# A change to a kernel

A Trainium2 kernel in raw Bass. Each change is traced through the code before it is run; then its result is given, and at the end why.

## The inputs

From the reference program:

~~~python
D_MODEL = 2048
BATCH = 1
SEQ = 256
DEPTH = 2
PLE_DIM = 256
EPS = 1e-6
RW_HEAD_DIM = 64
RW_WIDTH = D_MODEL // 4
RW_HEADS = RW_WIDTH // RW_HEAD_DIM
RW_DECAY_RANK = 32
RW_AAA_RANK = 32
RW_GATE_RANK = 96
RW_LN_EPS = 64e-5
RW_COLS = 3 * RW_WIDTH + RW_DECAY_RANK + RW_AAA_RANK + RW_GATE_RANK
GD_HEAD_DIM = 128
GD_WIDTH = 3 * D_MODEL // 8
GD_HEADS = GD_WIDTH // GD_HEAD_DIM
GD_CONV = 5
GD_CHUNK = 64
GD_COLS = 4 * GD_WIDTH + 4 * GD_HEADS
ML_V_DIM = 128
ML_QK_DIM = 64
ML_WIDTH = D_MODEL - RW_WIDTH - GD_WIDTH
ML_HEADS = ML_WIDTH // ML_V_DIM
ML_CHUNK = 64
ML_GATE_CAP = 15.0
ML_COLS = 2 * ML_HEADS * ML_QK_DIM + 2 * ML_WIDTH + 4 * ML_HEADS
N_IN = RW_COLS + GD_COLS + ML_COLS
D_FF = 11 * D_MODEL // 4
FFN_CONV = 3
kernel_name = "hybrid_rwkv7_gdn_mlstm_encoder"
~~~

The reference program's inputs, by name, type and shape:

~~~text
x: float32 [1, 256, 2048]
p: float32 [2, 1, 256, 256]
norm_mix: float32 [2, 2048]
w_in: float32 [2, 2048, 7120]
rw_shift_mu: float32 [2, 2, 1696]
rw_w0: float32 [2, 2, 512]
rw_w2: float32 [2, 2, 32, 512]
rw_a0: float32 [2, 2, 512]
rw_a2: float32 [2, 2, 32, 512]
rw_g2: float32 [2, 96, 512]
rw_k_k: float32 [2, 512]
rw_k_a: float32 [2, 512]
rw_r_k: float32 [2, 8, 64]
rw_ln_g: float32 [2, 512]
rw_ln_b: float32 [2, 512]
gd_conv_w: float32 [2, 5, 2304]
gd_a_log: float32 [2, 2, 6]
gd_dt_bias: float32 [2, 2, 6]
gd_norm_g: float32 [2, 128]
ml_i_bias: float32 [2, 2, 6]
ml_f_bias: float32 [2, 2, 6]
ml_norm_g: float32 [2, 768]
w_out: float32 [2, 2048, 2048]
norm_ffn: float32 [2, 2048]
w_up: float32 [2, 2048, 11264]
ffn_conv_w: float32 [2, 3, 11264]
ffn_conv_b: float32 [2, 11264]
w_down: float32 [2, 5632, 2048]
norm_ple: float32 [2, 2048]
w_ple_gate: float32 [2, 2048, 2048]
w_ple_proj: float32 [2, 256, 2048]
norm_final: float32 [2048]
~~~

## The kernel

This version passes the check below. Parts that the changes do not touch are left out, as marked.

~~~python
from contextlib import ExitStack
import math
import concourse.bass as bass
from concourse import mybir
from concourse.bass import ds
F32 = mybir.dt.float32
F32R = mybir.dt.float32r
BF16 = mybir.dt.bfloat16
I16 = mybir.dt.int16
ALU = mybir.AluOpType
ACT = mybir.ActivationFunctionType
AX_X = mybir.AxisListType.X
P = 128
# ... lines 14 to 17 left out
def trunk(nc, x, p, norm_mix, w_in, rw_shift_mu, rw_w0, rw_w2, rw_a0, rw_a2, rw_g2, rw_k_k, rw_k_a,
# ... lines 19 to 22 left out
    T = x.shape[1]
# ... lines 24 to 85 left out
    with ExitStack() as ctx:
        def mono(ap, k=None):
            return ap.rearrange("p a c -> p (a c)")
# ... lines 89 to 91 left out
        def at(name, shape, offset, dt=F32):
            return nc.alloc_sbuf_tensor_at(name, shape, dt, offset=offset)
        def sb(name, shape, dt=F32):
            nonlocal place
            tensor = at(name, shape, place, dt)
            place += -(-math.prod(shape[1:]) * (2 if dt == BF16 else 4) // 32) * 32
            return tensor
# ... lines 99 to 112 left out
        lnp = sb("lnp", [P, 2, RW])
        gdn = sb("gdn", [P, P])
        gpar = sb("gpar", [P, 4, 2 * GH])
        ident = sb("ident", [P, P])
        ones = sb("ones", [P, P])
# ... lines 118 to 124 stand in the diff
        epsb = sb("epsb", [P, 4])
        small = sb("small", [P, 16])
        ssum = sb("ssum", [P, NT * D // 512])
        heads = sb("heads", [P, 12, P])
        OL, OT, Vt = heads[:, 0:4, :], heads[:, 4:8, :], heads[:, 8:12, :]
        prow = heads[:, 0:PT, :]
        pin = mono(heads[:, PT:PT + NT * PLE // P, :]).rearrange("p (t c) -> p t c", t=NT)
# ... lines 132 to 148 left out
        TN = [sb(f"TN{d}", [P, 4, P]) for d in range(2)]
        TT = [sb(f"TT{d}", [P, 4, P]) for d in range(2)]
        xs_place = place
        XS = [sb(f"XS{d}", [P, 4, P]) for d in range(2)]
        lev_full = [at(f"lev_full{d}", [P, LEVELS, P], xs_place + 4 * 4 * P * d - 2 * 4 * 4 * P, BF16) for d in range(2)]
# ... lines 154 to 159 stand in the diff
        first_swa = at("first_swa", [P, 2, 2, T], place)
        swa = [first_swa] + [UA[:, 4 * c - 4:4 * c, :].rearrange("p (k d) t -> p k d t", k=2) for c in range(1, RC)]
        KBt = [sb(f"KBt{d}", [P, 2, P]) for d in range(2)]
        rf = [sb(f"rf{d}", [P, 2, P]) for d in range(2)]
# ... lines 164 to 193 left out
        msq = mono(KB[1][:, :, :]).rearrange("p (k c) -> p k c", c=P)
# ... lines 195 to 199 left out
        uf = [XS[d][:, 2:4, :] for d in range(2)]
        S0 = [XS[d][:, 0:2, :] for d in range(2)]
        ufg = [scores[d][:, 0, 2:4, :] for d in range(2)]
        S0g = [scores[d][:, 0, 0:2, :] for d in range(2)]
        pT = XS[0][:, :, :].rearrange("p a c -> p (a c)").rearrange("p (k t) -> p k t", t=T)
        ps = [ctx.enter_context(nc.psum_tensor(f"ps{i}", [P, 512], F32)) for i in range(8)]
        NAMES = """consts masks h_in rows_in mixp_in pin_in proj_in nf_in mixp_free w2_in mln_in
# ... lines 207 to 209 left out
            inv_tn1 inv_x inv_xs inv_q inv_t inv_tn inv_tq inv_tt0 inv_tt1 inv_th
# ... lines 211 to 218 left out
        S = {n: sem(n) for n in NAMES}
        block = ctx.enter_context(nc.Block())
        FIRST = (0, NT - 1)
        LAST_COL = (P - 1, 0)
        LEV = LEVELS
# ... lines 224 to 229 stand in the diff
        def bmid(ap, n):
            return ap.unsqueeze(1).to_broadcast([ap.shape[0], n, ap.shape[1]])
        w_in_v = w_in.rearrange("l (k p) n -> l p k n", p=P)
        w_out_v = w_out.rearrange("l (k p) n -> l p k n", p=P)
# ... lines 234 to 260 left out
        def mixer_params(L):
# ... lines 262 to 264 left out
            for i, src in enumerate((gd_dt_bias, gd_a_log, ml_i_bias, ml_f_bias)):
# ... lines 266 to 277 left out
        def third(ap, k):
            return ap.rearrange("p (k c) -> p k c", k=k)
# ... lines 280 to 288 left out
        def _(sp):
# ... lines 290 to 307 left out
            with sp.Fori(0, DEPTH) as L:
                base = sp.snap(L * SL)
                gated = sp.snap(L * NU + (NU + 1))
                for i, b in enumerate(blocks):
# ... lines 312 to 321 left out
                for g in range(GP + 1):
                    for i in range(NO):
                        for j, k in enumerate(OUT_ROWS[g]):
# ... lines 325 to 355 left out
            for h in range(2):
                for t in range(NT):
                    cols = slice(h * D // 2, (h + 1) * D // 2)
# ... lines 359 to 362 left out
        def _(pool):
# ... lines 364 to 366 left out
            for dst, v in ((ones[:], 1.0), (one_h[:], 1.0), (ident[:], 0.0), (headones[:], 0.0), (prow, 0.0),
# ... lines 368 to 383 left out
            for d in range(2):
                step, cm = ((1, -1), (-1, 1))[d]
                for j in range(2):
                    sel(pred[d][:, j, :], one_h[:], ALU.is_gt, 0, [[step, P]], cm)
            pool.drain()
            for m in range(LEVELS):
                b = 1 << m
                for d in range(2):
                    cols = lev_full[d][:, m, :].rearrange("p (n w) -> p n w", w=2 * b)
                    early, late = (cols[:, :, 0:b], cols[:, :, b:2 * b])[::1 - 2 * d]
                    one3 = one_h[:, :].rearrange("p (n w) -> p n w", w=2 * b)[:, :, 0:b]
                    lo, nb = (b, 0)[d], P // (2 * b)
                    sel(early, one3, ALU.is_ge, -lo, [[-2 * b, nb], [0, b]], 1)
                    pool.memset(late, 0.0)
                    pool.drain()
                    sel(early, early, ALU.is_ge, lo + b - 1, [[2 * b, nb], [0, b]], -1)
                    pool.drain()
# ... lines 401 to 408 stand in the diff
                def rw_products(c):
                    n = pool.snap(L * RC + c)
                    n2 = pool.snap(n * 2)
                    r_, k_ = zrw[:, c, :], zrw[:, c + RC, :]
# ... lines 413 to 422 left out
                    for d in range(2):
                        pool.wait_ge(S["rw_exp"], n2 + (d + 1))
                        pool.tensor_tensor(KB[d][:, :, :], KB[d][:, :, :], bmid(ew[d][:, 1, :], 2), ALU.mult)
                        pool.tensor_tensor(ARC[c % 2][d][:, :, 0, :], third(ch[:, 4, :], 2), third(ew[d][:, 2, :], 2), ALU.mult)
                        pool.tensor_tensor(ARC[c % 2][d][:, :, 1, :], third(r_, 2), up_to[d], ALU.mult)
# ... lines 428 to 439 left out
                o2 = mono(OL[:, 0:2, :], 2)
# ... lines 441 to 448 left out
                def rw_out(c, n):
                    cols = slice(c * P, (c + 1) * P)
# ... lines 451 to 454 left out
                    pool.tensor_tensor(y2, y2, bmid(lnp[:, 0, cols], 2), ALU.mult)
                    pool.drain()
                    pool.tensor_tensor(y2, y2, bmid(lnp[:, 1, cols], 2), ALU.add)
# ... lines 458 to 485 left out
                for i in range(GP):
# ... lines 487 to 501 left out
                    pool.wait_ge(S["inv_tn1"], pool.snap(L * (2 * (RC + GP)) + (i * 2 + 2 * RC)) + 2)
# ... lines 503 to 534 left out
        def _(pe):
# ... lines 536 to 541 left out
            def mm(o_, a, b, start, stop):
                return pe.matmul(o_, a, b, start=start, stop=stop, skip_group_check=True)
# ... lines 544 to 558 left out
            def token_product(hi, lo, slot0, base, kt, bank_of, before=None, after=None, at_slot=None):
                for i in range(NO):
# ... lines 561 to 568 left out
                            for kk in range(KS):
                                c = KS * k + kk
                                last = product(ps[bank_of(i, t)][:, :], (hi[:, c, t * P:(t + 1) * P], lo[:, c, t * P:(t + 1) * P]),
                                               wparts(slot, kk, 0, 512), c == 0, c == kt - 1)
                        last.then_inc(S["slot_done"], 1)
# ... lines 574 to 583 stand in the diff
                for j, matrix in enumerate((ident, centre)):
                    for t in range(NT):
                        last = mm(ps[banks[1]][:, j * T + t * P:j * T + (t + 1) * P], zrw[:, c + 2 * RC, t * P:(t + 1) * P], matrix[:],
                                  True, True)
                last.then_inc(S["rw_vt"], 1)
# ... lines 589 to 593 left out
            def rw_strict(c, n2):
                for d in range(2):
                    pe.wait_ge(S["rw_ops"], n2 + (d + 1))
                    for h in range(2):
                        for t in range(NT):
                            hp = slice(64 * h, 64 * h + 64)
# ... lines 600 to 602 left out
            def rw_scores(c, d):
                for h in range(2):
                    for t in range(NT):
                        hp = slice(64 * h, 64 * h + 64)
# ... lines 607 to 609 left out
            def invert(m2, nt, between=None, inside=None):
                ml = pe.snap(m2 * LEV)
                ms = pe.snap(m2 * SMALL)
                mt = (pe.snap(m2 * (SMALL // 2)), pe.snap(m2 * (LEV // 2)))
                for lv in range(LEV):
                    for d in range(2):
# ... lines 616 to 618 left out
                        if lv == 0:
                            pe.wait_ge(S["inv_tn1"], m2 + (d + 1))
                        elif lv <= SMALL:
                            pe.wait_ge(S["inv_tn"], ms + (2 * lv - 1 + d))
                        else:
# ... lines 624 to 630 stand in the diff
                                last = mm(ps[4 * d][F, cols], nt(d, j)[E, F], TNb[d][E, j, :], True, True)
                        last.then_inc(S["inv_x"], 1)
                    for d in range(2):
                        E, F = EARLY[d], LATE[d]
                        if inside and (lv, "t", d) in inside:
                            inside[lv, "t", d]()
                        pe.wait_ge(S["inv_xs"], ml + (2 * lv + d + 1))
                        if lv == LEV - 1 and d == 0:
                            pe.wait_ge(S["inv_th"], m2 + 1)
                        elif lv:
                            pe.wait_ge(S[f"inv_tt{d}"], mt[d] + lv)
                        if lv == LEV - 2:
                            for j in range(4):
                                last = mm(ps[4 * d][E, HB * j:HB * j + HB], TTb[d][E, j, :], XSb[d][E, j, :], True, True)
# ... lines 645 to 651 stand in the diff
                                last = mm(ps[4 * d + 2][E, cols], XSb[d][F, j, :], TT[d][F, j, F], True, True)
                        last.then_inc(S["inv_t"], 1)
                    if between and lv in between:
                        between[lv]()
            def inverted(m2, d):
                if d:
                    pe.wait_ge(S["inv_tt1"], m2 * (LEV // 2) + LEV)
                else:
                    pe.wait_ge(S["inv_th"], m2 + 2)
            def turn_chunk(q, g, bank):
                pe.wait_ge(S["h_chunk"], q)
                for t in range(NT):
                    for c in range(4):
                        last = turn(ps[bank + t][:, c * P:(c + 1) * P], H[:, t, (4 * g + c) * P:(4 * g + c + 1) * P])
# ... lines 666 to 670 left out
            for L in range(DEPTH):
                base = pe.snap(L * SL)
                hq = L * (3 * NO)
                def turn_scales(q, bank):
                    pe.wait_ge(S["rstd_ready"], q)
                    for t in range(NT):
                        last = mm(ps[bank][:, t * P:(t + 1) * P], small[:, 4 + t:5 + t].to_broadcast([P, P]), ident[:], True, True)
# ... lines 678 to 708 left out
                for i, (kind, b, c0, tiles) in enumerate(blocks):
# ... lines 710 to 751 left out
                def rw_pair(c, more):
# ... lines 753 to 758 left out
                    def output_scores():
                        if c:
                            pe.wait_ge(S["rw_yc"], n)
                        for d in range(2):
                            pe.wait_ge(S["rw_scc"], n8 + (d + 3))
                            for h in range(2):
                                for t in range(NT):
                                    hp = slice(64 * h, 64 * h + 64)
# ... lines 767 to 799 left out
                    inside = {(lv, phase, 0): keep_quarters_busy for lv in range(2, LEV - 1) for phase in "xt"}
                    inside[2, "x", 0] = busy_beside_keys
                    for phase in "xt":
                        inside[LEV - 1, phase, 0] = lambda: keep_quarters_busy(1)
# ... lines 804 to 872 left out
                mh = slice(0, MH)
                def ml_pair(n, n2, stage):
                    if stage == 1:
                        pe.wait_ge(S["ml_in"], n + 1)
                        for d in range(2):
                            for h in range(2):
                                last = mm(ps[4 * d + 3][:, h * T:(h + 1) * T], small[mh, 8 + h:9 + h].to_broadcast([MH, P]),
                                          mrow[d], True, True)
                            last.then_inc(S["ml_mb"], 1)
                    if stage == 2:
                        pe.wait_ge(S["ml_arg"], n2 + 2)
                        for h in range(2):
                            hp = slice(64 * h, 64 * h + 64)
# ... lines 886 to 903 left out
                def ml_back():
                    pe.wait_ge(S["ml_rows"], L + 1)
                    for j, rowt in enumerate((TN[0], TT[0])):
                        rr = mono(rowt[0:MH, :, :], 4)
# ... lines 908 to 912 left out
                def turn_out(g):
# ... lines 914 to 920 left out
                    for t in range(NT):
                        for c, col in enumerate(cols):
# ... lines 923 to 938 left out
                for i in range(GP):
# ... lines 940 to 945 left out
                    for j, bank in enumerate((7, 5)):
                        last = mm(ps[bank][:, :], ones[:], mono(KB[j][:, :, :], 2), True, True)
                    last.then_inc(S["gd_ssq"], 1)
                    def decays(d, j):
                        for h in range(2):
                            for t in range(NT):
                                o_ = slice((2 * h + t) * P, (2 * h + t + 1) * P)
                                lg = gs[:, 0 + 2 * t + d, h:h + 1].to_broadcast([P, P])
                                lb = gs[:, 4 + 2 * t + d, h:h + 1].to_broadcast([P, P])
# ... lines 955 to 988 left out
                    invert(m2, lambda d, j: scores[d][:, 2, j, :], {lv: lambda lv=lv: ml_pair(n, n2, lv) for lv in (1, 2, 4, 5)},
                           {(0, "x", 1): lambda: out_slot(i, 1), (0, "t", 0): before_t, (2, "t", 0): lambda: out_slot(i, 2),
                            (LEV - 2, "t", 0): lambda: out_slot(i, 3), (LEV - 1, "t", 0): lambda: out_slot(i, 4)})
                    out_slot(i, 5)
                    for d in range(2):
# ... lines 994 to 996 left out
                        for h in range(2):
                            last = mm(ps[4 * d][:, h * P:(h + 1) * P], TT[d][:, 2 * h + F, :], TN[d][:, 2 * h + F, :], True, True)
                        last.then_inc(S["gd_u"], 1)
                    pe.wait_ge(S["ml_numc"], n2 + 2)
                    for d in range(2):
                        F = FIRST[d]
                        pe.wait_ge(S["gd_uf"], n2 + (d + 1))
                        for h in range(2):
                            last = mm(ps[4 * d + 2][:, h * P:(h + 1) * P], XS[d][:, h, :], ufg[d][:, h, :], True, True)
# ... lines 1006 to 1107 left out
        def _(act):
            act.wait_ge(S["consts"], 1)
            def a(o_, i_, f, **kw):
                return act.activation(o_, i_, f, **kw)
# ... lines 1112 to 1119 left out
            def rms(q):
                for t in range(NT):
                    act.drain()
                    a(small[:, 12:12 + NO], ssum[:, NO * t:NO * (t + 1)], ACT.Copy, accum_out=small[:, t:t + 1])
                act.drain()
                return a(small[:, 2:2 + NT], small[:, 0:NT], ACT.Sqrt, scale=1.0 / D, bias=epsb[:, 0:1])\
# ... lines 1126 to 1130 left out
            def rsqrt(o_, i_, scale, bias):
                a(o_, i_, ACT.Ln, scale=scale, bias=bias)
                act.drain()
                return a(o_, o_, ACT.Exp, scale=-0.5)
            def rw_keys(c):
                kc = rows["k_k"] + c
                a(ch[:, 1, :], zrw[:, c + RC, :], ACT.Copy, scale=par[:, kc:kc + 1])
                act.drain()
                a(ch[:, 2, :], ch[:, 1, :], ACT.Square).then_inc(S["rw_sq"], 1)
            def rw_factors(c):
                for d in range(2):
                    last = a(ch[:, 5 - 5 * d, :], swa[c][:, 1, d, :], ACT.Identity,
                      scale=par[:, rows["k_a"] + c:rows["k_a"] + c + 1], bias=k_a1[:, c:c + 1])
                return last
            def rw_norms(c, n, logs, exps, banks=(1, 5)):
                if logs:
                    act.wait_ge(S["rw_ssq"], n + 1)
                    a(ch[:, 3, :], ps[banks[0]][:, 0:T], ACT.Ln, bias=epsb[:, 0:1])
                    if c > 1:
                        act.wait_ge(S["rw_var"], n - 1)
                        a(st[:, 2, :], st[:, 1, :], ACT.Ln, scale=1.0 / 64, bias=epsb[:, 1:2])
                    ready_exps()
                if exps:
                    act.drain()
                    a(ch[:, 3, :], ch[:, 3, :], ACT.Exp, scale=-0.5)
                    if c > 1:
                        a(st[:, 2, :], st[:, 2, :], ACT.Exp, scale=-0.5).then_inc(S["rw_rstd"], 1)
                    rc = rows["r_k"] + c
                    a(ch[:, 2, :], zrw[:, c, :], ACT.Copy, scale=par[:, rc:rc + 1])
                    act.drain().then_inc(S["rw_rn"], 1)
                    act.wait_ge(S["rw_vt"], n + 1)
                    for j, turned in enumerate((Vr, Vm)):
                        last = a(mono(turned[c % 2], 2), ps[banks[1]][:, j * T:(j + 1) * T], ACT.Copy)
                    last.then_inc(S["rw_vtc"], 1)
            def rw_decays(c, n2, d):
                act.wait_ge(S["rw_cs"], n2 + (d + 1))
                for t in range(NT):
                    a(ew[d][:, 1, t * P:(t + 1) * P], up_to[d][:, t, :], ACT.Exp, scale=KAPPA, bias=mid[d][:, 5 + t:6 + t])
                act.drain()
                for t in range(NT):
                    a(sums[d][:, t, :], sums[d][:, t, :], ACT.Exp, scale=-KAPPA, bias=mid[d][:, t:t + 1])
                a(mid[d][:, 3 + c % 2:4 + c % 2], mid[d][:, 2:3], ACT.Exp, scale=-1.0)
                act.drain()
                a(third(ew[d][:, 2, :], 2), ahead_of[d], ACT.Copy, scale=-1.0).then_inc(S["rw_exp"], 1)
            def t1(m2, between=None):
                ml = act.snap(m2 * LEV)
                ms = act.snap(m2 * SMALL)
                for lv in range(LEV):
                    if lv == LEV - 2:
                        for d in range(2):
                            act.wait_ge(S["inv_q"], m2 + (d + 1))
                            a(TNb[d][EARLY[d], :, :], third(ps[4 * d][EARLY[d], 0:2 * P], 4), ACT.Copy)\
                                .then_inc(S["inv_tq"], 1)
                    for d in range(2):
                        if lv >= SMALL and d == 0:
                            continue
                        if lv < SMALL:
                            act.wait_ge(S["inv_tn"], ms + (2 * lv + d + 1))
# ... lines 1189 to 1195 stand in the diff
                        else:
                            last = a(TT[d][EARLY[d], :, LATE[d]], third(ps[4 * d + 2][EARLY[d], 0:2 * P], 4), ACT.Copy)
                        last.then_inc(S[f"inv_tt{d}"], 1)
                    if between:
                        between(lv)
            def split_hi(base, landed, first, end):
                for slot in range(first, end):
# ... lines 1203 to 1205 left out
                    a(whi[:, slot % RING, :, 0:w], ring[:, slot % RING, :, 0:w], ACT.Copy).then_inc(S["hi_ready"], 1)
            def turned_hi(psum_sem, hi_sem, q8, row=None, groups=range(4), first=0):
                for g in groups:
                    for t in range(NT):
                        act.wait_ge(S[psum_sem], q8 + (2 * g + t + 1))
                        bank = third(ps[(first + 2 * g) % 8 + t][:, :], 4)
                        if row is None:
                            last = a(uhi[:, 4 * g:4 * g + 4, t * P:(t + 1) * P], bank, ACT.Copy)
                        for c in range(4 if row is not None else 0):
                            k = 4 * g + c
                            last = a(uhi[:, k, t * P:(t + 1) * P], bank[:, c, :], ACT.Copy, scale=par[:, row + k:row + k + 1])
                        last.then_inc(S[hi_sem], 1)
            for i in range(NO - 1):
                squares(0, i, mono(XS[1][:, :, :]))
# ... lines 1220 to 1224 left out
            for L in range(DEPTH):
# ... lines 1226 to 1247 left out
                def lora(c, banks):
                    act.wait_ge(S["lora_psum"], L * 4 + (c + 1))
                    for j, nm in enumerate(("w0", "a0")):
# ... lines 1251 to 1257 left out
                def beside(i, k):
# ... lines 1259 to 1275 left out
                    if (i, k) == (NB - 1, 8):
                        act.wait_ge(S["gate_psum"], L + 1)
                        for t in range(NT):
                            last = a(sgate[:, t, :], ps[6 + t][:, :], ACT.Copy)
# ... lines 1280 to 1282 left out
                def centre(i):
# ... lines 1284 to 1287 left out
                    for c, w in enumerate(tiles):
                        if kind == "rw":
                            sc, dst = mu_mid[:, RC * b + c:RC * b + c + 1], zrw[:, RC * b + c, :]
                        elif kind == "lora":
# ... lines 1292 to 1295 left out
                        last = a(dst, blk_raw[0:w, c, :], ACT.Copy, scale=sc)
                    last.then_inc(S["blk_centre"], 1)
                for i, (kind, b, c0, tiles) in enumerate(blocks):
                    end = SL_IN + KSLOTS * (i + 1)
                    for k in range(1, KSLOTS + 1):
# ... lines 1301 to 1303 left out
                        if i == 0 and k == 4:
                            squares(act.snap(L * (3 * NO)), NO - 1, mono(XS[1][:, :, :]))
                            rms(L * 3 + 1)
                        if i == 0 and k == KSLOTS:
                            act.wait_ge(S["rep_psum"], L * 2 + 1)
                            a(rstd_row, ps[3][:, 0:T], ACT.Copy).then_inc(S["rep_ready"], 1)
# ... lines 1310 to 1317 left out
                    for c, w in enumerate(tiles):
                        dst = zmq[:, 3 * b + c, :] if kind == "mlq" else blk_raw[0:w, c, :]
                        last = a(dst, ps[4 * (1 - i % 2) + c][0:w, T:2 * T], ACT.Copy)
                    last.then_inc(S["blk_low"], 1)
                def gate_factors(lv):
                    if lv == 1:
                        act.wait_ge(S["gd_sp"], L + 1)
                        a(gpar[:, 1, :], gpar[:, 1, :], ACT.Exp)
                        a(gx[:, 1, :, :], gx[:, 1, :, :], ACT.Exp, scale=-1.0)
# ... lines 1327 to 1329 left out
                        a(gy[:, 1, :, :], gy[:, 0, :, :], ACT.Tanh, scale=1.0 / ML_GATE_CAP).then_inc(S["ml_tanh"], 1)
                    if lv == 3:
                        act.wait_ge(S["ml_f"], L + 1)
                        fg = gy[:, 1, :, 2 * MH:4 * MH]
                        a(fg, fg, ACT.Exp, scale=-1.0)
# ... lines 1335 to 1344 left out
                def rw_pair(c, more):
# ... lines 1346 to 1349 left out
                    for h in range(2):
                        for d in range(2):
                            act.wait_ge(S["rw_sc"], n6 + (d + 1))
                            a(scores[d][:, 0:2, 2 * h:2 * h + 2, :],
                              ps[4 * d + 2 - h][:, :].rearrange("p (t k c) -> p k t c", t=2, k=2), ACT.Copy).then_inc(S["rw_scc"], 1)
                    def between_levels(lv):
                        if lv == 0:
                            for d in range(2):
                                act.wait_ge(S["rw_sc"], n6 + (d + 3))
                                for h in range(2):
                                    last = a(scores[d][:, 3, 2 * h:2 * h + 2, :],
                                             third(ps[4 * d + 1 + 2 * h][:, T * (1 - h):T * (2 - h)], 2), ACT.Copy)
# ... lines 1362 to 1365 left out
                        if lv == 1:
                            for d in range(2):
                                act.wait_ge(S["rw_sc"], n6 + (d + 5))
                                a(mono(KBt[d][:, :, :], 2), ps[4 * d + 3][:, T:2 * T], ACT.Copy).then_inc(S["rw_scc"], 1)
# ... lines 1370 to 1381 left out
                    for src, dst, k, done in (("rw_u", uf, 0, "rw_uf"), ("rw_pv2", rf, 1, "rw_rf2"), ("rw_u2", uf, 1, "rw_uf2")):
                        for d in range(2):
                            bank = {"rw_u": ps[4 * d][:, 0:T], "rw_pv2": ps[4 * d + 2][:, 0:T], "rw_u2": ps[4 * d][:, T:2 * T]}[src]
                            act.wait_ge(S[src], n2 + (d + 1))
                            a(third(dst[d][:, k, :], 2), own(bank), ACT.Copy).then_inc(S[done], 1)
# ... lines 1387 to 1389 left out
                def ml_pair(n2, lv):
                    if lv == 2:
                        for d in range(2):
                            act.wait_ge(S["ml_arg"], n2 + (d + 1))
                            a(ml_flat(d), ml_flat(d), ACT.Exp, scale=-1.0).then_inc(S["ml_d"], 1)
                def turned_out(q):
                    for t in range(NT):
                        act.wait_ge(S["yt_psum"], q + (t + 1))
                        a(yhi[:, :, t * P:(t + 1) * P], third(ps[(1, 5)[t]][:, :], 4), ACT.Copy).then_inc(S["yt_hi"], 1)
                def partial_out(ng, sg, i):
                    act.wait_ge(S["wo_added"], ng + (i - 1))
                    act.wait_ge(S["slot_done"], sg + (RING + SL_OUT + 2 * i + 2))
                    for t in range(NT):
                        last = a(partial[i % 2][:, t, :], ps[OUT_BANKS[i][t]][:, :], ACT.Copy)
# ... lines 1404 to 1406 left out
                def square_logs(n):
                    act.wait_ge(S["gd_ssq"], n + 1)
                    for j in range(2):
                        a(mono(ewg[j], 2), ps[(7, 5)[j]][:, :], ACT.Ln, bias=epsb[:, 0:1])
                def norms():
                    for j in range(2):
                        last = a(ewg[j], ewg[j], ACT.Exp, scale=-0.5)
                    last.then_inc(S["gd_rn"], 1)
                for i in range(GP):
# ... lines 1416 to 1421 left out
                    if i == 0:
# ... lines 1423 to 1426 left out
                        a(mgates[:, 2, :, :], mgates[:, 1, :, :], ACT.Exp, scale=-1.0).then_inc(S["ml_expm"], 1)
# ... lines 1428 to 1435 left out
                    a(mono(Vt, 4), ps[2][:, :], ACT.Copy).then_inc(S["gd_vtc"], 1)
                    act.wait_ge(S["gd_kt"], n + 1)
                    a(mono(OT, 4), ps[3][:, :], ACT.Copy).then_inc(S["gd_ktc"], 1)
# ... lines 1439 to 1442 left out
                    def between_levels(lv):
# ... lines 1444 to 1446 left out
                        if lv == LEV - 2:
# ... lines 1448 to 1451 left out
                    for src, dst, lo, done in (("gd_u", ufg, 0, "gd_uf"), ("gd_us", KBt, T, "gd_usc")):
# ... lines 1453 to 1457 left out
                        for d in range(2):
                            act.wait_ge(S[src], n2 + (d + 1))
                            a(mono(dst[d][:, :, :], 2), ps[4 * d][:, lo:lo + T], ACT.Copy).then_inc(S[done], 1)
# ... lines 1461 to 1465 left out
                    a(st[:, 2, :], st[:, 1, :], ACT.Ln, scale=1.0 / P, bias=epsb[:, 0:1])
# ... lines 1467 to 1469 left out
                    a(st[:, 2, :], st[:, 2, :], ACT.Exp, scale=-0.5).then_inc(S["gd_rstd"], 1)
# ... lines 1471 to 1477 left out
                for i in range(NO):
                    first = SL_OUT + OUT_SLOTS * GP + 2 * i + AHEAD
                    split_hi(sl, la, first, first + 1)
                    if i:
                        squares(hq, i - 1, mono(XS[1][:, :, :]))
# ... lines 1483 to 1486 left out
                def up_centre(i, n, g):
# ... lines 1488 to 1490 left out
                    for c in range(4):
                        tap = rows["fconv"] + FTAPS // 2 * 2 * FT + FT * g + c
                        bias = rows["fbias"] + FT * g + c
                        last = a(up_buf(g)[:, c, :], up_raw(g)[:, c, :], ACT.Identity, scale=par[:, ds(i * 4 + tap, 1)],
                                 bias=par[:, ds(i * 4 + bias, 1)])
                    last.then_inc(S["up_vact" if g else "up_gact"], 1)
                def up_block(i, n, sli, lai, g, before):
                    first = SL_UP + KSLOTS * g + AHEAD
                    split_hi(sli, lai, first, first + 1)
                    if before is None:
                        squares(hq, NO - 1, mono(XS[1][:, :, :]))
# ... lines 1502 to 1511 left out
                    if before is None:
                        act.wait_ge(S["rep_psum"], L * 2 + 2)
                        a(rstd_row, ps[7][:, 0:T], ACT.Copy).then_inc(S["rep_ready"], 1)
                    act.wait_ge(S["slot_done"], sli + (RING + SL_UP + KSLOTS * (g + 1)))
                    act.wait_ge(S["up_vconv" if g else "up_gconv"], n + 1)
                    for c in range(4):
                        last = a(up_raw(g)[:, c, :], ps[4 * g + c][:, T:2 * T], ACT.Copy)
# ... lines 1519 to 1531 left out
                for i in range(NO):
                    first = SL_DOWN + FT // KS * i + AHEAD
                    split_hi(sl, la, first if i else first + 2, first + TURN_SLOT)
                    if i:
                        squares(hq, i - 1, mono(scores[1][:, 0, :, :]))
                        turned_hi("ut_psum", "ut_hi", uq, rows["norm2"], (i - 1,))
                    split_hi(sl, la, first + TURN_SLOT, first + FT // KS)
                for i in range(NO):
                    end = SL_PLE + KSLOTS * (i + 1)
                    for k in range(KSLOTS):
# ... lines 1542 to 1544 left out
                        if i == 0 and k == 3:
                            squares(hq, NO - 1, mono(XS[1][:, :, :]))
# ... lines 1547 to 1551 left out
                    if i:
                        squares(act.snap(L * (3 * NO) + 3 * NO), i - 1, mono(XS[1][:, :, :]))
# ... lines 1554 to 1556 left out
                    for t in range(NT):
                        last = a(mono(TN[t][:, :, :], 4), ps[4 * (1 - i % 2) + t][:, :], ACT.Sigmoid, scale=small[:, 4 + t:5 + t])
                    last.then_inc(S["ple_sig"], 1)
            a(small[:, 10:11], epsb[:, 0:1], ACT.Sqrt)
            squares(3 * NO * DEPTH, NO - 1, mono(XS[1][:, :, :]))
            rms(3 * DEPTH + 1)
            act.wait_ge(S["rstd_ready"], 3 * DEPTH + 1)
            for h in range(2):
                cols = slice(h * D // 2, (h + 1) * D // 2)
                a(weighted[:, 1, cols], weighted[:, 1, cols], ACT.Copy, scale=small[:, 5:6]).then_inc(S["fin_out1"], 1)
        @block.vector
        def _(v):
# ... lines 1569 to 1595 left out
            def turned_lo(hi_sem, ready_sem, q8, row=None, groups=range(4), first=0):
                for g in groups:
                    for t in range(NT):
                        v.wait_ge(S[hi_sem], q8 + (2 * g + t + 1))
                        bank = third(ps[(first + 2 * g) % 8 + t][:, :], 4)
                        if row is None:
                            last = v.tensor_tensor(ulo[:, 4 * g:4 * g + 4, t * P:(t + 1) * P], bank,
                                                   uhi[:, 4 * g:4 * g + 4, t * P:(t + 1) * P].bitcast(F32), SUB)
                        for c in range(4 if row is not None else 0):
                            k = 4 * g + c
                            last = v.scalar_tensor_tensor(ulo[:, k, t * P:(t + 1) * P], bank[:, c, :], par[:, row + k:row + k + 1],
# ... lines 1607 to 1617 left out
            def add_residual(i, end, sl):
                v.wait_ge(S["slot_done"], sl + (RING + end))
                for t in range(NT):
                    hh = H[:, t, 512 * i:512 * i + 512]
                    last = v.tensor_tensor(hh, hh, ps[2 * i + t][:, :], ADD)
# ... lines 1623 to 1632 stand in the diff
                    for d in range(2):
                        if before_last and lv == 0 and d == 1:
# ... lines 1635 to 1642 stand in the diff
                        if lv >= SMALL and d:
# ... lines 1644 to 1650 stand in the diff
                            last.then_inc(S["inv_th"], 1)
                        else:
                            v.tensor_copy(TT[0][EARLY[0], :, LATE[0]], third(ps[2][EARLY[0], 0:2 * P], 4)).then_inc(S["inv_th"], 1)
                    if between:
                        between(lv)
# ... lines 1656 to 1677 left out
            for L in range(DEPTH):
# ... lines 1679 to 1698 left out
                def taps_of(i):
                    kind, b, c0, tiles = blocks[i]
                    groups = []
                    for c, w in enumerate(tiles):
# ... lines 1703 to 1705 left out
                        elif kind == "rw":
# ... lines 1707 to 1714 left out
                for i, (kind, b, c0, tiles) in enumerate(blocks):
# ... lines 1716 to 1734 left out
                    if i == NB - 2:
                        for d in range(2):
                            rw_decays(0, d)
                        v.tensor_copy(scores[0][:, 2, :, :], bmid(ident[:, :], 4))
                    if kind in BY_CHANNEL:
# ... lines 1740 to 1742 left out
                        for c, w in enumerate(tiles):
# ... lines 1744 to 1746 left out
                        if kind == "lora":
                            for c, w in enumerate(tiles):
                                dst = blk_raw[0:w, c, :]
                                last = v.tensor_tensor(dst, dst, rstd_row[0:w, :], MUL)
                        else:
                            dst = zmq[:, 3 * b:3 * b + 3, :] if kind == "mlq" else blk_raw[:, 0:len(tiles), :]
                            last = v.tensor_tensor(dst, dst, bmid(rstd_row, len(tiles)), MUL)
# ... lines 1754 to 1764 left out
                def gate_logs(lv):
                    if lv == 0:
                        v.tensor_tensor(gx[:, 0, :, 0:NG], zgt[:, :, GW:GW + NG], bmid(gpar[:, 0, :], NT), ADD)
                        v.tensor_scalar(gx[:, 0, :, NG:2 * NG], zgt[:, :, GW + NG:GW + 2 * NG], -1.0, None, MUL)
                        for j in range(2):
                            last = v.tensor_tensor(gy[:, 0, :, NM * j:NM * (j + 1)],
                                                   zmt[:, :, 2 * MW + NM * j:2 * MW + NM * (j + 1)], bmid(gpar[:, 2 + j, :], NT), ADD)
# ... lines 1772 to 1774 left out
                    if lv == 2:
# ... lines 1776 to 1778 left out
                        v.scalar_tensor_tensor(gates[:, 0, :, :], gx[:, 2, :, 0:NG], -1.0, bmid(gpar[:, 1, :], NT), MUL, MUL)
# ... lines 1780 to 1809 left out
                def rw_start(n2):
                    for d in range(2):
                        v.wait_ge(S["rw_nt"], n2 + (d + 1))
                        v.tensor_copy(st[:, 3, d:d + 1], ps[4 * d][:, 0:1])
                        for h in range(2):
                            v.copy_predicated(mono(scores[d][:, 2, 2 * h:2 * h + 2, :]), mono(pred[d][:, :, :]).bitcast(I16),
                                              ps[4 * d + h][:, 0:T])
                        invert_start(d, scores[d][:, 2, :, :])
                def rw_pair(c, more):
# ... lines 1819 to 1821 left out
                    def between_levels(lv):
# ... lines 1823 to 1826 left out
                        if lv == 4:
                            for d in range(2):
                                v.wait_ge(S["rw_pv"], n2 + (d + 1))
                                v.tensor_copy(third(rf[d][:, 0, :], 2), own(ps[4 * d + 3][:, 0:T])).then_inc(S["rw_rf"], 1)
# ... lines 1831 to 1849 left out
                v.tensor_copy(scores[1][:, 2, :, :], bmid(ident[:, :], 4))
# ... lines 1851 to 1861 left out
                lf_r, F_r, e_r, M_r, m_r = (mono(b_[0:MH, :, :], 4) for b_ in (XS[0], XS[1], TN[0], TN[1], TT[0]))
# ... lines 1863 to 1924 left out
                def turned_out(q):
                    for t in range(NT):
                        v.wait_ge(S["yt_hi"], q + (t + 1))
                        v.tensor_tensor(ylo[:, :, t * P:(t + 1) * P], third(ps[(1, 5)[t]][:, :], 4),
                                        yhi[:, :, t * P:(t + 1) * P].bitcast(F32), SUB).then_inc(S["yt_ready"], 1)
                for i in range(GP):
# ... lines 1931 to 1959 left out
                    for h in range(2):
                        kh, qh = zgd[:, i * 2 + (GH + h), :], zgd[:, i * 2 + h, :]
                        v.tensor_tensor(AR[h][:, :, 0, :], third(kh, 2), third(ewg[1][:, h, :], 2), MUL)
                        last = v.scalar_tensor_tensor(AR[h][:, :, 1, :], third(qh, 2), P ** -0.5, third(ewg[0][:, h, :], 2), MUL, MUL)
# ... lines 1964 to 1968 left out
                    for d in range(2):
                        masked_scores(d, 0)
                        v.drain()
                        v.tensor_tensor(scores[d][:, 2, :, :], scores[d][:, 2, :, :], bmid(ident[:, :], 4), ADD)
# ... lines 1973 to 1976 left out
                    for d in range(2):
                        F = FIRST[d]
                        v.wait_ge(S["inv_t"], m2 * LEV + (2 * LEV - 1 + d))
                        for h in range(2):
                            for t in range(NT):
                                v.tensor_scalar(TN[d][:, 2 * h + t, :], Vt[:, 2 * h + t, :], gs[:, 20 + 2 * t + d, h:h + 1], None, MUL)
# ... lines 1983 to 1988 left out
                    for d in range(2):
                        v.wait_ge(S["gd_state"], n2 + (d + 1))
                        v.tensor_copy(mono(S0g[d], 2), ps[4 * d + 2][:, 0:T]).then_inc(S["gd_s0"], 1)
# ... lines 1992 to 2148 left out
~~~

## The check

Each version is built for the chip and then run in the instruction-level simulator with its race detector on. The run must end, and the outputs must be finite and agree with the reference within bounds. A version can fail by a data race, a semaphore race, a deadlock, NaN or inf, wrong values, a read of memory that it has not written, or a refusal by the build. The simulator fills memory that was never written with NaN and refuses most reads of bytes that still belong to an earlier tile. The race detector takes semaphore waits and drains, with what follows from them, as order. Queue order serves between TensorE's matmuls and transposes, except in the row-tile case below; on another engine it does not order a compute instruction's write after an earlier compute instruction's read, whatever the distance. It also counts as data races, when nothing orders them, two engines on one PSUM bank and 32-partition quadrant, reads included; two matmuls from different row tiles of one tiling mode into one bank and quadrant; and two Pool instructions in which different Q7 cores both read or both write the same 16 partitions, the cores being counted from each operand's start partition. A wait on an engine's compute instruction covers its earlier compute instructions. Most reads of SBUF or PSUM bytes last written under another tensor's name are refused, padding included.

## Change 1, to the kernel above

~~~diff
--- before.py
+++ after.py
@@ -118,7 +118,11 @@
         headones = sb("headones", [P, P])
         incl = [sb(f"incl{d}", [P, P]) for d in range(2)]
         LEVELS, HB = 6, P // 2
-        lev = [sb(f"lev{d}", [P, LEVELS, HB], BF16) for d in range(2)]
+        QB = P // 4
+        lev = [sb(f"lev{d}", [P, LEVELS - 1, QB], BF16) for d in range(2)]
+        lev_top = [sb(f"lev_top{d}", [P, HB], BF16) for d in range(2)]
+        placed = sb("placed", [P, 2, QB], BF16)
+        parity = sb("parity", [P, 2])
         pred = [sb(f"pred{d}", [P, 2, P], BF16) for d in range(2)]
         centre = sb("centre", [P, P])
         one_h = sb("one_h", [P, P], BF16)
@@ -154,6 +158,8 @@
         TNb, TTb = ([TN[d][:, 2 * i:2 * i + 2, :].rearrange("p a c -> p (a c)").rearrange("p (j c) -> p j c", c=HB)
                      for d in range(2)] for i in range(2))
         XSb = [XS[d][:, 0:2, :].rearrange("p a c -> p (a c)").rearrange("p (j c) -> p j c", c=HB) for d in range(2)]
+        TNq, TTq = ([TN[d][:, 2 * i, :].rearrange("p (j c) -> p j c", c=QB) for d in range(2)] for i in range(2))
+        XSq, last_TNq = ([XS[d][:, i, :].rearrange("p (j c) -> p j c", c=QB) for d in range(2)] for i in range(2))
         AR = [at(f"AR{d}", [P, NT, 2, P], u_place + 4096 + 2048 * d) for d in range(2)]
         ARC = [AR, [at(f"odd_ar{d}", [P, NT, 2, P], odd_ar + 2048 * d) for d in range(2)]]
         KB = [at(f"KB{d}", [P, 2, T], u_place + 2048 * d) for d in range(2)]
@@ -224,6 +230,7 @@
         SMALL = 4
         assert LEV == SMALL + 2 and 1 << (SMALL + 1) == 32
         EARLY = HALVES = (slice(0, HB), slice(HB, P))
+        QUARTERS = [slice(QB * q, QB * q + QB) for q in range(4)]
         LATE = EARLY[::-1]
         def bc(ap, n):
             return ap.unsqueeze(2).to_broadcast([ap.shape[0], ap.shape[1], n])
@@ -401,8 +408,16 @@
                     sel(lev_full[d][:, m, :], lev_full[d][:, m, :], ALU.not_equal, 0, [[-1, P]], 1, 1.0)
             pool.drain()
             for d in range(2):
+                for quarter in QUARTERS:
+                    pool.tensor_copy(lev[d][quarter, :, :], lev_full[d][quarter, 0:LEVELS - 1, quarter])
                 for half in HALVES:
-                    pool.tensor_copy(lev[d][half, :, :], lev_full[d][half, :, half])
+                    pool.tensor_copy(lev_top[d][half, :], lev_full[d][half, LEVELS - 1, half])
+            pool.memset(placed[:, :, :], 0.0)
+            pool.memset(parity[:, :], 0.0)
+            pool.drain()
+            for q, quarter in enumerate(QUARTERS):
+                pool.memset(placed[quarter, q % 2, :], 1.0)
+                pool.memset(parity[quarter, q % 2:q % 2 + 1], 1.0)
             pool.drain().then_inc(S["masks"], 1)
             with pool.Fori(0, DEPTH) as L:
                 base = pool.snap(L * SL)
@@ -574,10 +589,10 @@
                     if after:
                         after(i)
             def keep_busy(bank=3):
-                mm(ps[bank][:, 0:T], one_h[:, :], lev[0][:, 0:4, :], True, True)
+                mm(ps[bank][:, 0:T], one_h[:, :], pred[0][:, :, :], True, True)
             def keep_quarters_busy(bank=3):
                 for half in HALVES:
-                    mm(ps[bank][half, 0:T], one_h[half, half], lev[0][half, 0:4, :], True, True)
+                    mm(ps[bank][half, 0:T], one_h[half, half], pred[0][half, :, :], True, True)
             def rw_norms(c, n, banks=(1, 5)):
                 pe.wait_ge(S["rw_sq"], n + 1)
                 mm(ps[banks[0]][:, 0:T], headones[:], ch[:, 2, :], True, True).then_inc(S["rw_ssq"], 1)
@@ -624,7 +639,11 @@
                             pe.wait_ge(S["inv_tq"], m2 + (d + 1))
                         for j in range(4):
                             cols = slice(HB * j, HB * j + HB)
-                            if lv < LEV - 1:
+                            if lv < SMALL:
+                                for quarter in QUARTERS:
+                                    last = mm(ps[4 * d][quarter, QB * j:QB * j + QB], nt(d, j)[quarter, quarter], TNq[d][quarter, j, :],
+                                              True, True)
+                            elif lv < LEV - 1:
                                 for half in HALVES:
                                     last = mm(ps[4 * d][half, cols], nt(d, j)[half, half], TNb[d][half, j, :], True, True)
                             else:
@@ -645,7 +664,11 @@
                             last.then_inc(S["inv_q"], 1)
                         for j in range(4):
                             cols = slice(HB * j, HB * j + HB)
-                            if lv < LEV - 1:
+                            if lv < SMALL:
+                                for quarter in QUARTERS:
+                                    last = mm(ps[4 * d + 2][quarter, QB * j:QB * j + QB], XSq[d][quarter, j, :], TTq[d][quarter, j, :],
+                                              True, True)
+                            elif lv < LEV - 1:
                                 for half in HALVES:
                                     last = mm(ps[4 * d + 2][half, cols], XSb[d][half, j, :], TTb[d][half, j, :], True, True)
                             else:
@@ -1189,7 +1212,12 @@
                         else:
                             act.wait_ge(S["inv_t"], ml + (2 * lv + d + 1))
                         if lv < SMALL:
-                            last = a(mono(TTb[d]), ps[4 * d + 2][:, 0:2 * P], ACT.Copy)
+                            if lv < SMALL - 1:
+                                last = a(mono(TTq[d]), ps[4 * d + 2][:, 0:P], ACT.Copy)
+                            else:
+                                for k in range(2):
+                                    last = a(TTb[d][:, :, QB * k:QB * k + QB], third(ps[4 * d + 2][:, 0:P], 4), ACT.Copy,
+                                             scale=parity[:, k:k + 1])
                         elif lv == SMALL:
                             for half in HALVES:
                                 last = a(TT[d][half, :, half], third(ps[4 * d + 2][half, 0:2 * P], 4), ACT.Copy)
@@ -1623,10 +1651,10 @@
                 last.then_inc(S["h_chunk"], 1)
             def invert_start(d, nt):
                 v.drain()
-                for half in HALVES:
-                    v.tensor_tensor(TTb[d][half, :, :], nt[half, :, half], bmid(lev[1 - d][half, 0, :], 4), MUL)
+                for quarter in QUARTERS:
+                    v.tensor_tensor(TTq[d][quarter, :, :], nt[quarter, :, quarter], bmid(lev[1 - d][quarter, 0, :], 4), MUL)
                 v.drain()
-                v.transpose(mono(TNb[d]), mono(TTb[d])).then_inc(S["inv_tn1"], 1)
+                v.transpose(mono(TNq[d]), mono(TTq[d])).then_inc(S["inv_tn1"], 1)
             def invert(m2, between=None, before_last=None):
                 ml = v.snap(m2 * LEV)
                 for lv in range(LEV):
@@ -1635,8 +1663,11 @@
                             before_last()
                         v.wait_ge(S["inv_x"], ml + (2 * lv + d + 1))
                         if lv < LEV - 1:
-                            v.tensor_tensor(XSb[d], third(ps[4 * d][:, 0:2 * P], 4), bmid(lev[d][:, lv + 1, :], 4), MUL)\
-                                .then_inc(S["inv_xs"], 1)
+                            if lv < SMALL:
+                                last = v.tensor_tensor(XSq[d], third(ps[4 * d][:, 0:P], 4), bmid(lev[d][:, lv + 1, :], 4), MUL)
+                            else:
+                                last = v.tensor_tensor(XSb[d], third(ps[4 * d][:, 0:2 * P], 4), bmid(lev_top[d][:, :], 4), MUL)
+                            last.then_inc(S["inv_xs"], 1)
                         else:
                             v.tensor_copy(mono(XSb[d][LATE[d], :, :]), ps[4 * d][LATE[d], 0:2 * P]).then_inc(S["inv_xs"], 1)
                     for d in range(2):
@@ -1644,7 +1675,14 @@
                             continue
                         v.wait_ge(S["inv_t"], ml + (2 * lv + d + 1))
                         if lv < SMALL:
-                            v.transpose(mono(TNb[d]), ps[4 * d + 2][:, 0:2 * P]).then_inc(S["inv_tn"], 1)
+                            if lv < SMALL - 1:
+                                v.transpose(mono(TNq[d]), ps[4 * d + 2][:, 0:P]).then_inc(S["inv_tn"], 1)
+                            else:
+                                v.transpose(mono(last_TNq[d]), ps[4 * d + 2][:, 0:P])
+                                v.drain()
+                                v.tensor_tensor(TNb[d].rearrange("p j (k c) -> p j k c", c=QB),
+                                                last_TNq[d].unsqueeze(2).to_broadcast([P, 4, 2, QB]),
+                                                placed[:, :, :].unsqueeze(1).to_broadcast([P, 4, 2, QB]), MUL).then_inc(S["inv_tn"], 1)
                         elif lv == SMALL:
                             for half in HALVES:
                                 last = v.tensor_copy(TT[0][half, :, half], third(ps[2][half, 0:2 * P], 4))
~~~

### Trace

1. Hunks in order.
- Allocation: `lev` shrinks to [P, 5, 32] bf16; new `lev_top` [P, 64], `placed` [P, 2, 32], `parity` [P, 2].
- Views: `TNq` = `TN[d][:, 0, :]`, `TTq` = `TN[d][:, 2, :]`, `XSq` = `XS[d][:, 0, :]`, `last_TNq` = `XS[d][:, 1, :]`, each [P, 4, 32].
- `QUARTERS`: four 32-partition slices.
- Pool setup: quarter copies into `lev`, half copies into `lev_top`, memsets of `placed` and `parity`, then `masks`.
- `keep_busy` and `keep_quarters_busy` read `pred[0]` instead of `lev[0]`.
- PE X phase, lv < 4: four quarter matmuls per j into `ps[4d]`.
- PE T phase, lv < 4: the same into `ps[4d+2]`.
- ACT `t1`: lv < 3 copies into `TTq`; lv = 3 writes `TTb` twice with scale `parity`.
- `invert_start`: quarter products into `TTq`, transpose into `TNq`.
- DVE X phase: `XSq` with `lev`, or `XSb` with `lev_top`.
- DVE T phase: transpose into `TNq`; at lv = 3 via `last_TNq`, then a product with `placed` into `TNb`.

2. Space. Per partition `lev` goes from 2×768 to 2×320 bytes. Added are 2×128, 128 and 32. Total 1056 against 1536, so space shrinks.

3. Pool copies. Do different Q7 cores touch the same 16 partitions without order? Counted from the start partition, each quarter copy uses cores 0–1 on its own 32 partitions. `lev_top` copies use cores 0–3 on 64 partitions. No `pool.drain()` stands between the quarter loop and the half loop.
- Copy A, quarter 1: reads `lev_full[d][32:64, 0:5, 32:64]`. Partitions 32–47 go to core 0, 48–63 to core 1.
- Copy B, half 0: reads `lev_full[d][0:64, 5, 0:64]`. Partitions 32–47 go to core 2, 48–63 to core 3.
- Different cores thus both read partitions 32–47. Different cores also both write them, in `lev` and `lev_top`. The same holds for quarter 3 against half 1, on partitions 96–111.
- The check counts as a data race two Pool instructions in which different cores both read or both write the same 16 partitions. It does not ask that the bytes overlap.
- In the passing code both `d` used `HALVES` alone, so each partition always met the same core.

4. The memsets that follow. `pool.memset(placed[:, :, :], 0.0)` starts at partition 0 and spans 128, again without a drain after the copies. Partitions 64–79 go to core 4. The half-1 copy into `lev_top[1]` writes partitions 64–79 with core 0, and so does the quarter-2 copy. This is a second unordered pair of writers by different cores. After the drain, the memsets of quarter q touch `placed` and `parity` with the same core mapping, and quarters are disjoint; that group is clean. The Trainium skill, GPSIMD Engine Reference, states that consecutive Pool instructions are no barrier between the cores. The finding of steps 3 and 4 stands, at setup, before `masks` is raised.

5. `keep_busy`. `pred[0][:, :, :]` has 2×128 = 256 columns, equal to T, bf16 like `one_h`. Pool writes it in `sel(pred[d][:, j, :], ...)` before the drains leading to `masks`. The PE wait on `masks` is left out. DVE only reads `pred`, in `copy_predicated`. No new hazard appears.

6. Quarter matmuls, X phase. For j = 0, quarter q: operands start at partition 32q, output at partition 32q of `ps[4d]`, columns 0:32. For j = 3, columns 96:128. Row tile q always writes quadrant q, so different row tiles share the bank but never the quadrant. Every matmul has start and stop true, and nothing accumulates; cleared bits do not matter. The Trainium skill, TensorE: Matmul & The Clock Gate, allows tile positions 0/32/64/96 matching the operand partitions. It also notes a hardware fault for quadrant 3 in its bus table; whether the builder refuses position (96, 96) is not shown.

7. Mode change on a bank. At lv = 4, half matmuls write `ps[4d]` after the quarter ones. PE waits on `inv_tn >= ms + (2*4 - 1 + d)`, raised by DVE after it waited for `inv_t` of lv = 3. That orders the two modes.

8. Level validity. `lev` index lv+1 runs 1..4 for lv = 0..3, within 0..4. Level m = 4 has b = 16 and blocks of 32, which lie inside a diagonal quarter. lv = 4 uses level 5, b = 32, blocks of 64, which is `lev_top`. DVE transposes 32×32 blocks, matching [P, 4×32].

9. Aliasing of `TTq` and `TNb`. `TNb` covers `TN[d][:, 0:2]`, `TTb` covers `TN[d][:, 2:4]`. At lv = 3 DVE writes `TNb`, over `TNq`. PE last read `TNq` in the X phase of lv = 3, before `inv_x`, which DVE waited on. ACT writes `TTb` over `TTq` after `inv_tn >= ms + 7 + d`; this follows DVE's wait on `inv_t`, hence PE's T-phase read. The two ACT writes for k = 0 and 1 hit disjoint columns.

10. `last_TNq` in `XS[d][:, 1]`. DVE writes it after `inv_t` of lv = 3. Earlier PE readers of that region, such as `XS[d][:, h, :]` in the previous pair, precede `inv_t` in PE queue order. The `v.drain()` orders the transpose before the product that reads it. At lv = 4, DVE's `XSb` write covers it. That write waits on `inv_x`, which PE raises after `inv_tn`, attached to the product itself. The write-after-read is closed by that chain.

11. Bank `ps[4d+2]` at lv = 3. DVE reads it in the transpose; `inv_tn` comes from the later product. ACT reads only after `inv_tn`, so the engines do not meet. Both ACT reads precede `inv_tt{d}`, set on `last`.

12. Values at lv = 3. Partition p in quarter q gets its block in column group k = q % 2 and zero in the other. That is the block diagonal within each half, for both `TNb` and `TTb`. The sources are fully written PSUM columns 0:128, so no NaN is multiplied by zero. The product has out [P, 4, 2, 32], three free dims, and both SBUF inputs start at partition 0.

13. Semaphore counts. Each of `inv_xs`, `inv_tn`, `inv_tn1`, `inv_x`, `inv_t` still increments once per level and d. No deadlock arises.

14. Weighing. The inversion logic traces as ordered and correct. A build refusal of the tile at partition 96 is possible but not shown. The Pool setup mixes quarter, half and full-width instructions with no drain, so different cores read and write the same 16 partitions on every schedule. The forecast is a data race reported during mask setup; a pass needs the detector to require overlapping bytes.

Verdict before the run: it fails with a data race (chance of passing: 35 in 100).

### Result

The version failed with a data race.

~~~text
RaceCondition: Serialization hazard (Pool instruction with Q7 core 0 reading SBUF partitions 32-47 then Pool instruction with Q7 core 2 reading SBUF partitions 32-47): the earlier instruction is Pool instruction #76 and engine Pool is only synchronized with Pool instructions through #74 when the current instruction issues; two Q7 cores both reading, or both writing, the same 16 SBUF partitions at the same time can corrupt data and hang the Pool engine (seen on trn2 hardware). Make the Pool engine wait for the earlier instruction's completion before it issues the current one.
Earlier instruction:
I-2774 :  PL TensorCopy out=[dt.bfloat16@lev0_67_set+5120:[[160, 32], [1, 160]]] in=[dt.bfloat16@lev_full0_102_set+24608:[[768, 32], [128, 5], [1, 32]]] 
Current instruction:
I-2777 :  PL TensorCopy out=[dt.bfloat16@lev_top0_69_set:[[64, 64], [1, 64]]] in=[dt.bfloat16@lev_full0_102_set+640:[[768, 64], [1, 64]]] 
~~~

## Trying a fix

Step 3 found it: I-2774 (#76) is the quarter-1 copy for d = 0, core 0 on partitions 32-47; I-2777 is the half-0 copy into `lev_top`, core 2 there. Each change of span, including step 4's memsets and the turn to d = 1, needs a drain.

~~~diff
--- before.py
+++ after.py
@@ -411,6 +411,8 @@
                 for quarter in QUARTERS:
                     pool.tensor_copy(lev[d][quarter, :, :], lev_full[d][quarter, 0:LEVELS - 1, quarter])
+                pool.drain()
                 for half in HALVES:
                     pool.tensor_copy(lev_top[d][half, :], lev_full[d][half, LEVELS - 1, half])
+                pool.drain()
             pool.memset(placed[:, :, :], 0.0)
             pool.memset(parity[:, :], 0.0)
~~~

The drains separate quarter copies from half copies, d = 0's half copies from d = 1's quarter copies, and the last half copies from the full-width memsets. Within each group every partition meets one core mapping. No semaphore count or byte of space changes. The remaining risk is a second fault hidden by the early stop, in the quarter matmuls at partition 96 or the expansion at level 3; the orders traced there appear closed, so a pass is likely. Chance of passing: 77 in 100.

The patched version passed the check.

The run confirms the cure for build and simulator (not run on a chip): the drains order the conflicting copies and the memsets. The quarter, half and view changes all stay. The drain after the half copies was not tested alone. The patch drains once per copy loop for each `d`; taking all quarter copies first, then a drain, all half copies and another drain would need fewer.

## Why change 1 failed

The deciding rule is the check's: two Pool instructions in which different Q7 cores both read or both write the same 16 partitions need an order, disjoint bytes included, and cores are counted from the operand's start partition. The earlier kernel had no drain here either; copying by `HALVES` alone gave each partition one core. The message reports this hazard as seen on trn2 hardware.

The trace in hindsight. Step 3 decided it: it named the reported pair, with both cores and the partitions. Step 13 is false as worded: `inv_tn1` is raised once per inversion and `d`, in `invert_start`, and `inv_tn` only for `lv < SMALL`, not once per level. The change leaves these counts as they were, so its conclusion of no deadlock stands.

Step 4's second fault, the full-width memsets after the copies, is absent from the patched version, whose second added drain precedes them; it was not run alone. Step 4's finding that the final memsets are clean is borne out: they passed with no drain among them. Step 5 rested on a left-out `masks` wait. The pass settles, for build and simulator, step 6's doubt on tile (96, 96) and bears out the ordering and values of steps 7 to 12. The message settles step 14's doubt: overlapping bytes are not required.

To carry over. When a change puts Pool instructions with different start partitions (quarters, halves, full width) on the same partitions, adjacent or not, map each 16-partition group to its core from each operand's start partition. Check for a drain or wait wherever two cores both read or both write one group, even on disjoint bytes.
